# A change to a kernel

A Trainium2 kernel in Tile. Each change is traced through the code before it is run; then its result is given, and at the end why.

## The inputs

From the reference program:

~~~python
D_MODEL = 1024
BATCH = 1
SEQ = 512
DEPTH = 2
GRID_W = 64
CTX_LEN = 256
CONV_WIDTH = 512
CONV_K = 31
N_HEADS = 8
QK_DIM = 64
V_DIM = 2 * QK_DIM
ATTN_WIDTH = N_HEADS * V_DIM
QK_COLS = N_HEADS * 2 * QK_DIM
D_FF = 4 * D_MODEL
ROPE_BASE = 10000.0
N_FREQ_AXIS = QK_DIM // 4
Q_BLOCK = 128
EPS = 1e-6
CONV_OFF = 0
Q_OFF = CONV_OFF + 2 * CONV_WIDTH
K_OFF = Q_OFF + QK_COLS
V_OFF = K_OFF + QK_COLS
GATE_OFF = V_OFF + ATTN_WIDTH
IN_COLS = GATE_OFF + 2 * D_MODEL
kernel_name = "hybrid_conformer_diffattn_dit_block"
_drawn_inputs = setup_inputs
def setup_inputs(seed: int = 0) -> dict:
    key = jax.random.key(seed)
    ks = jax.random.split(key, 26)
    f = jnp.float32
    nrm = lambda k, shape, s: (jax.random.normal(k, shape, f) * s).astype(f)
    return {
        "x": nrm(ks[0], (BATCH, SEQ, D_MODEL), 1.0),
        "c": nrm(ks[1], (BATCH, D_MODEL), 1.0),
        "ctx": nrm(ks[2], (BATCH, CTX_LEN, D_MODEL), 1.0),
        "c_ctx": nrm(ks[3], (D_MODEL,), 1.0),
        "w_ada": nrm(ks[4], (DEPTH, D_MODEL, 6 * D_MODEL), 0.5 * D_MODEL ** -0.5),
        "b_ada": nrm(ks[5], (DEPTH, 6 * D_MODEL), 0.02),
        "norm1_g": 1.0 + nrm(ks[6], (DEPTH, D_MODEL), 0.02),
        "w_in": nrm(ks[7], (DEPTH, D_MODEL, IN_COLS), D_MODEL ** -0.5),
        "b_gate": nrm(ks[8], (DEPTH, 2 * D_MODEL), 0.02),
        "q_norm_g": 1.0 + nrm(ks[9], (DEPTH, QK_DIM), 0.02),
        "k_norm_g": 1.0 + nrm(ks[10], (DEPTH, QK_DIM), 0.02),
        "lam_q": nrm(ks[11], (DEPTH, 2, QK_DIM), 0.1),
        "lam_k": nrm(ks[12], (DEPTH, 2, QK_DIM), 0.1),
        "attn_norm_g": 1.0 + nrm(ks[13], (DEPTH, V_DIM), 0.02),
        "w_dw": nrm(ks[14], (DEPTH, CONV_K, CONV_WIDTH), CONV_K ** -0.5),
        "b_dw": nrm(ks[15], (DEPTH, CONV_WIDTH), 0.02),
        "conv_ln_g": 1.0 + nrm(ks[16], (DEPTH, CONV_WIDTH), 0.02),
        "conv_ln_b": nrm(ks[17], (DEPTH, CONV_WIDTH), 0.02),
        "w_conv_out": nrm(ks[18], (DEPTH, CONV_WIDTH, D_MODEL), CONV_WIDTH ** -0.5),
        "w_attn_out": nrm(ks[19], (DEPTH, ATTN_WIDTH, D_MODEL), ATTN_WIDTH ** -0.5),
        "w_out": nrm(ks[20], (DEPTH, D_MODEL, D_MODEL), D_MODEL ** -0.5),
        "norm2_g": 1.0 + nrm(ks[21], (DEPTH, D_MODEL), 0.02),
        "w_mlp1": nrm(ks[22], (DEPTH, D_MODEL, D_FF), D_MODEL ** -0.5),
        "w_mlp2": nrm(ks[23], (DEPTH, D_FF, D_MODEL), D_FF ** -0.5),
    }
def setup_inputs(seed=0):
    import zlib
    import numpy as np
    out = dict(_drawn_inputs(seed))
    spreads = {}
    factors = {'norm1_g': 8.0,
     'b_gate': 8.0,
     'q_norm_g': 8.0,
     'k_norm_g': 8.0,
     'lam_q': 6.775,
     'lam_k': 5.47,
     'attn_norm_g': 8.0,
     'b_dw': 8.0,
     'conv_ln_g': 8.0,
     'conv_ln_b': 8.0,
     'norm2_g': 4.277}
    for name, (base, spread) in spreads.items():
        noise = np.random.default_rng([zlib.crc32(name.encode()), seed]).standard_normal(out[name].shape)
        drawn = base * np.exp(spread * noise) if base else spread * noise
        out[name] = __import__('jax').numpy.asarray(drawn.astype(out[name].dtype))
    for name, factor in factors.items():
        out[name] = (out[name] * factor).astype(out[name].dtype)
    return out
~~~

## The kernel

This version passes the check below. Parts that the changes do not touch are left out, as marked.

~~~python
import math
from contextlib import ExitStack
import concourse.bass as bass
import concourse.tile as tile
from concourse import mybir
from concourse._compat import with_exitstack
F32 = mybir.dt.float32
F32R = mybir.dt.float32r
AF = mybir.ActivationFunctionType
ALU = mybir.AluOpType
AX = mybir.AxisListType
P = 128
D = 1024
KT = D // P
SEQ = 512
CTX = 256
NT = SEQ + CTX
NTT = NT // P
DEPTH = 2
H = 8
QK = 64
CW = 512
CT = CW // P
TAPS = 31
PAD = TAPS // 2
FF = 4096
EPS = 1e-6
Q_OFF = 2 * CW
K_OFF = Q_OFF + D
V_OFF = K_OFF + D
G_OFF = V_OFF + D
ZW = PAD + SEQ + PAD + CTX + PAD
ZC = PAD + SEQ + PAD
C_ID, C_ONE, C_COS, C_SIN, C_SGN, C_END = 0, 128, 256, 512, 768, 896
R_BADA, R_N1, R_N2, R_BG, R_BDW, R_LNG, R_LNB, R_ANG, R_C, R_CC, R_END = (
    0, 48, 56, 64, 80, 84, 88, 92, 93, 101, 109)
LAT = slice(0, SEQ)
CTXS = slice(SEQ, NT)
def f32(ap):
    return ap.bitcast(F32)
# ... lines 41 to 47 left out
):
    nc = tc.nc
    PSUM = bass.MemoryType.PSUM
    DRAM = bass.MemoryType.DRAM
    cpool = ctx.enter_context(tc.tile_pool(name="cpool", bufs=1))
    lpool = ctx.enter_context(tc.tile_pool(name="lpool", bufs=2))
    wpool = ctx.enter_context(tc.tile_pool(name="wpool", bufs=2))
    hpool = ctx.enter_context(tc.tile_pool(name="hpool", bufs=1))
    spool = ctx.enter_context(tc.tile_pool(name="spool", bufs=2))
    dpool = ctx.enter_context(tc.tile_pool(name="dpool", bufs=1, space=DRAM))
    psA = ctx.enter_context(tc.tile_pool(name="psA", bufs=2, space=PSUM))
    def mm_tile(name):
        return psA.tile([P, 512], F32, tag="mm", name=name)
    def split(hi, lo, src, lo_eng=None):
        nc.scalar.activation(out=hi, in_=src, func=AF.Copy)
        (lo_eng or nc.vector).tensor_tensor(out=lo, in0=src, in1=f32(hi), op=ALU.subtract)
    def raw_slab(src, name):
        r = state["tp"].tile([P, KT, 256], F32, tag="raw", name=name, bufs=state["nraw"])
        nc.sync.dma_start(r, src)
        return r
    def load_slab(src, name, shape=(KT, 256), lo_eng=None):
        r = state["tp"].tile([P, *shape], F32, tag="raw", name=f"r_{name}", bufs=state["nraw"])
        if isinstance(src, (list, tuple)):
            for dst, s in src:
                nc.sync.dma_start(r[:, :, dst], s)
        else:
            state["load"] = nc.sync.dma_start(r, src)
        hi = wpool.tile([P, *shape], F32R, tag="whi", name=f"h_{name}")
        lo = wpool.tile([P, *shape], F32R, tag="wlo", name=f"l_{name}")
# ... lines 77 to 80 left out
    def rows(src, col0, ncols):
        return src[:, col0 : col0 + ncols].rearrange("(k p) n -> p k n", p=P)
    def mm3(ps, st, mv, first, last):
        (sh, sl), (mh, ml) = st, mv
        nc.tensor.matmul(ps, sh, mh, start=first, stop=False)
        nc.tensor.matmul(ps, sh, ml, start=False, stop=False)
        nc.tensor.matmul(ps, sl, mh, start=False, stop=last)
    def fm_block(ps, w, m0, a, toks, nk=KT, lo_last=False):
        if lo_last:
# ... lines 90 to 100 left out
    cst = cpool.tile([P, C_END], F32, name="cst")
# ... lines 102 to 106 left out
    mhalf = cpool.tile([P, 8], F32, name="mhalf")
    nc.gpsimd.memset(mhalf, -0.5)
    xs_d = [dpool.tile([P, KT, NT], F32, name=f"xs_d{i}") for i in range(DEPTH)]
    at_d = [dpool.tile([H, P, NT], F32, name=f"at_d{i}") for i in range(DEPTH)]
    state = {}
    first = {}
    def qk_slab(i, h, lo_eng=None):
        return load_slab([(slice(0, P), rows(w_in[i], Q_OFF + h * P, P)),
                          (slice(P, 256), rows(w_in[i], K_OFF + h * P, P))], f"wqk{i}_{h}",
                         lo_eng=lo_eng)
    def v_slab(i, pr, lo_eng=None):
        return load_slab(rows(w_in[i], V_OFF + 256 * pr, 256), f"wv{i}_{pr}", lo_eng=lo_eng)
    def layer_params(i):
        L = {}
        mi = state["mi"]
        sm = state["tp"].tile([P, 512], F32, tag="t2k", bufs=3, name=f"sm{i}")
# ... lines 123 to 127 left out
        both = lpool.tile([P, 2, P], F32, tag="cols", name=f"cols{i}")
# ... lines 129 to 131 left out
        gr = lpool.tile([P, 2, QK], F32, tag="gr", name=f"gr{i}", bufs=1)
# ... lines 133 to 135 left out
        tC = lpool.tile([P, 4, 2, QK], F32, tag="tC", name=f"tC{i}", bufs=1)
        tS = lpool.tile([P, 4, 2, QK], F32, tag="tS", name=f"tS{i}", bufs=1)
# ... lines 138 to 149 left out
        lq = lpool.tile([2, QK], F32, tag="lq", name=f"lq{i}", bufs=1)
        lk = lpool.tile([2, QK], F32, tag="lk", name=f"lk{i}", bufs=1)
# ... lines 152 to 154 left out
        ls = lpool.tile([2, 1], F32, tag="ls", name=f"ls{i}", bufs=1)
# ... lines 156 to 159 left out
        nlam = lpool.tile([P, 1], F32, tag="nlam", name=f"nlam{i}")
        nc.vector.tensor_scalar(nlam, ps[:, 0:1], -lam_init, None, ALU.add)
        L["nlam"] = nlam
        ag = lpool.tile([P, 1], F32, tag="ag", name=f"ag{i}")
        nc.vector.tensor_scalar(ag, cols[:, R_ANG : R_ANG + 1], 1.0 - lam_init, None, ALU.mult)
        L["ag"] = ag
        L["ad"] = lpool.tile([P, 2, 48], F32, tag="ad", name=f"ad{i}")
        L["A1"] = lpool.tile([P, 2, KT], F32, tag="A1", name=f"A1{i}")
        L["A2"] = lpool.tile([P, 2, KT], F32, tag="A2", name=f"A2{i}")
        return L
    def ada_slab(i, L, s):
# ... lines 171 to 177 left out
        sb = state["tp"].tile([P, 512], F32, tag="t2k", bufs=3, name=f"adasb{i}_{s}")[:, :256]
# ... lines 179 to 192 left out
    def ada_gain(L, which, ks=slice(0, KT)):
        par, r0, nm = ((1, R_N1, "A1"), (4, R_N2, "A2"))[which]
        for s in range(2):
            nc.vector.scalar_tensor_tensor(
                out=L[nm][:, s, ks], in0=L["ad"][:, s, par * KT + ks.start : par * KT + ks.stop],
                scalar=1.0, in1=L["cols"][:, r0 + ks.start : r0 + ks.stop],
                op0=ALU.add, op1=ALU.mult)
    def rstd_bcast(colsum, n, scale, name, extra=None, eng=None):
        ms = spool.tile([P, 8], F32, tag="ms", name=f"ms_{name}")
# ... lines 202 to 208 left out
        dg = spool.tile([P, 4, P], F32, tag="dg", name=f"dg_{name}", bufs=1)
# ... lines 210 to 212 left out
    def bcast(ps, dg, n):
        nc.tensor.matmul(ps[:, : n * P], ones, dg[:, :n, :].rearrange("p t d -> p (t d)"),
                         start=True, stop=True)
    def norm_mod(xt, acc, toks, s, A, sh, hh, hl, name):
        mi = state["mi"]
        n = (toks.stop - toks.start) // P
        W = n * P
# ... lines 220 to 227 left out
        for k in range(KT):
            u = state["xp"].tile([P, 512], F32, tag="u", bufs=3, name=f"nu_{name}_{k}")
# ... lines 230 to 240 left out
    def sumsq(acc, xt, k, toks, name):
        if k == 0:
            nc.scalar.activation(out=acc[:, toks], in_=xt[:, k, toks], func=AF.Square)
        else:
            sq = state["xp"].tile([P, 512], F32, tag="u", bufs=3, name=f"nsq_{name}_{k}")
            W = toks.stop - toks.start
            nc.scalar.activation(out=sq[:, :W], in_=xt[:, k, toks], func=AF.Square)
            nc.vector.tensor_tensor(out=acc[:, toks], in0=acc[:, toks], in1=sq[:, :W], op=ALU.add)
    xpool = tc.tile_pool(name="xpool0", bufs=1, side="right", reuse_waits="tile")
    xp = xpool.__enter__()
    mpool = tc.tile_pool(name="mi0", bufs=2, space=PSUM)
    mp = mpool.__enter__()
    state["mi"] = lambda name: mp.tile([P, 512], F32, tag="mi", name=name)
    state["tp"], state["nraw"] = xp, 4
    XN = xp.tile([P, KT, NT], F32, tag="XN", name="XN0")
    X = xp.tile([P, KT, NT], F32, tag="X", name="X0")
    stp_ = tc.tile_pool(name="stage", bufs=4, reuse_waits="tile")
    stp = stp_.__enter__()
    xns = [stp.tile([P, D], F32, tag="xn", name=f"xn{t}", bufs=2) for t in range(NTT)]
    xrs = []
    for t in range(NTT):
        xr = stp.tile([P, D], F32, tag="xr", name=f"xr{t}", bufs=4)
        src = x[0, t * P : t * P + P, :] if t < 4 else ctx_in[0, (t - 4) * P : (t - 3) * P, :]
        nc.sync.dma_start(xr, src)
        xrs.append(xr)
        if t == 1:
            L = layer_params(0)
    w_qk = qk_slab(0, 0, nc.gpsimd)
    def flip(dst, src, t, name):
        for h in range(2):
            ps = mm_tile(f"{name}_{h}")
            for k in range(4):
                nc.tensor.transpose(ps[:, k * P : k * P + P],
                                    src[:, (4 * h + k) * P : (4 * h + k + 1) * P], ident)
            o = dst[:, 4 * h : 4 * h + 4, t * P : t * P + P]
            i_ = ps.rearrange("p (k d) -> p k d", k=4)
            if h == 0:
                nc.scalar.activation(out=o, in_=i_, func=AF.Copy)
            else:
                nc.vector.tensor_copy(o, i_)
    rs = spool.tile([P, 8], F32, tag="rs", name="rs", bufs=1)
# ... lines 282 to 290 left out
    cvec = cpool.tile([P, KT, 32], F32, name="cvec")
    nc.gpsimd.memset(cvec, 0.0)
    sg = spool.tile([P, 16], F32, tag="sg", name="sg", bufs=1)
# ... lines 294 to 298 left out
    hh = hpool.tile([P, KT, NT], F32R, tag="hh", name="h1h_0")
    hl = hpool.tile([P, KT, NT], F32R, tag="hl", name="h1l_0")
    ps_qk = [mm_tile(f"qk0_0_{t}") if t < 2 else
             mp.tile([P, 512], F32, tag="q0", name=f"qk0_0_{t}", bufs=4) for t in range(NTT)]
    def qk_part(k):
        for t in range(NTT):
            ts = slice(t * P, t * P + P)
            mm3(ps_qk[t][:, :256], (hh[:, k, ts], hl[:, k, ts]),
                (w_qk[0][:, k, :], w_qk[1][:, k, :]), k == 0, k == KT - 1)
# ... lines 308 to 328 left out
    def turn_tile(name):
        return mp.tile([P, 512], F32, tag="q0", name=name, bufs=4)
    for i in range(DEPTH):
        last = i == DEPTH - 1
        groups = [LAT] if last else [LAT, CTXS]
        halves = [slice(0, 256), slice(256, 512)] + ([] if last else [CTXS])
        qt_n = 4 if last else NTT
        nv = SEQ if last else NT
        cols = L["cols"]
        wi = w_in[i]
        qpool = tc.tile_pool(name=f"qpool{i}", bufs=2, side="right", reuse_waits="tile")
        qp = qpool.__enter__()
        apool = tc.tile_pool(name=f"apool{i}", bufs=2, reuse_waits="tile")
        ap = apool.__enter__()
        state["tp"], state["nraw"] = ap, 1
        def tp_tile(name):
            return pX.tile([P, 512], F32, tag="tp", name=name)
        def hst(k, t):
            s = slice(t * P, t * P + P)
            return hh[:, k, s], hl[:, k, s]
        zt = [None] * CT
        Z = None
        def conv_a(s):
            nonlocal Z
            if Z is None:
                Z = qp.tile([P, CT, ZW], F32, tag="qk", name=f"z{i}")
                for z0 in (0, PAD + SEQ, ZC + CTX):
                    nc.gpsimd.memset(Z[:, :, z0 : z0 + PAD], 0.0)
            w = load_slab(rows(wi, 256 * s, 256), f"wca{i}_{s}")
            for m in range(2):
                cc = 2 * s + m
                z = zt[cc] = Z[:, cc]
                for g in groups:
                    W = g.stop - g.start
                    ps = mm_tile(f"ca{i}_{cc}_{g.start}")
                    fm_block(ps[:, :W], w, m * P, lambda k: (hh[:, k], hl[:, k]), g)
                    z0 = PAD if g is LAT else ZC
                    nc.scalar.activation(out=z[:, z0 : z0 + W], in_=ps[:, :W], func=AF.Copy)
                    yield 5.3 if g is LAT else 2.7
        def conv_g(s):
            w = load_slab(rows(wi, CW + 256 * s, 256), f"wcg{i}_{s}")
            for m in range(2):
                cc = 2 * s + m
                for g in groups:
                    W = g.stop - g.start
                    ps = mm_tile(f"cg{i}_{cc}_{g.start}")
                    fm_block(ps[:, :W], w, m * P, lambda k: (hh[:, k], hl[:, k]), g)
                    z0 = PAD if g is LAT else ZC
                    sgt = ap.tile([P, 768], F32, tag="e0", name=f"sg{i}_{cc}_{g.start}", bufs=2)
                    nc.scalar.activation(out=sgt[:, :W], in_=ps[:, :W], func=AF.Sigmoid)
                    zz = zt[cc][:, z0 : z0 + W]
                    nc.vector.tensor_tensor(out=zz, in0=zz, in1=sgt[:, :W], op=ALU.mult)
                    yield 5.3 if g is LAT else 2.7
        wg = {}
        def gate_slab(half, s):
            wg[half, s] = load_slab(rows(wi, G_OFF + half * D + 256 * s, 256),
                                    f"wg{i}_{half}_{s}", lo_eng=nc.gpsimd)
        def conv_g1_ahead():
            g = conv_g(1)
            yield next(g)
            gate_slab(1, 0)
            yield from g
            gate_slab(1, 1)
        QKt, Vt = {}, {}
        hq = QK // 2
        def qk_head(h):
            pre = first.pop("ps") if h == 0 else []
            w = first.pop("w") if h == 0 else qk_slab(i, h)
            QA = qp.tile([P, 6, NT], F32R, tag="qk", name=f"qk{i}_{h}")
            QH, QL = QA[:, 0:4], QA[:, 4:6]
            R = ap.tile([P, NTT, 4], F32, tag="rqk", name=f"rqk{i}_{h}")
            QKt[h] = QH, QL, R
            def project(t):
                given = t < len(pre)
                ps = pre[t] if given else mm_tile(f"qk{i}_{h}_{t}")
                for k in range(0 if given else KT):
                    mm3(ps[:, :256], hst(k, t), (w[0][:, k], w[1][:, k]), k == 0, k == KT - 1)
                rw = ap.tile([P, 4, QK], F32, tag="rw", name=f"rw{i}_{h}_{t}", bufs=4)
                nc.scalar.activation(out=rw, in_=ps[:, :256].rearrange("p (g d) -> p g d", g=4),
                                     func=AF.Copy)
                sq = ap.tile([P, 4, QK], F32, tag="sc", name=f"sq{i}_{h}_{t}", bufs=4)
# ... lines 410 to 417 left out
                d = ap.tile([P, 4, 2, QK], F32, tag="dup", name=f"dup{i}_{h}_{t}", bufs=3)
                if t < 4:
                    a = ap.tile([P, 4, QK], F32, tag="sc", name=f"ra{i}_{h}_{t}", bufs=4)
                    b = ap.tile([P, 4, QK], F32, tag="sc", name=f"rb{i}_{h}_{t}", bufs=4)
                    v4 = rw.rearrange("p (s m) d -> p s m d", s=2)
                    bv = b.rearrange("p (s m) d -> p s m d", s=2)
                    nc.gpsimd.tensor_tensor(
                        out=a.rearrange("p (s m) d -> p s m d", s=2), in0=v4,
                        in1=L["tC"][:, t].unsqueeze(2).to_broadcast([P, 2, 2, QK]), op=ALU.mult)
                    for lo, o in ((0, hq), (hq, 0)):
                        nc.gpsimd.tensor_tensor(
                            out=bv[:, :, :, lo : lo + hq], in0=v4[:, :, :, o : o + hq],
                            in1=L["tS"][:, t, :, lo : lo + hq].unsqueeze(2)
                            .to_broadcast([P, 2, 2, hq]), op=ALU.mult)
                    nc.vector.tensor_tensor(
                        out=d, in0=a.unsqueeze(2).to_broadcast([P, 4, 2, QK]),
                        in1=b.unsqueeze(2).to_broadcast([P, 4, 2, QK]), op=ALU.add)
                else:
                    for s in range(2):
                        nc.gpsimd.tensor_tensor(
                            out=d[:, 2 * s : 2 * s + 2],
                            in0=rw[:, 2 * s : 2 * s + 2].unsqueeze(2).to_broadcast([P, 2, 2, QK]),
                            in1=L["gr"][:, s].unsqueeze(1).unsqueeze(1)
                            .to_broadcast([P, 2, 2, QK]), op=ALU.mult)
                return d
            def turn(t, d):
                nm = f"qkT{i}_{h}_{t}"
                tp = turn_tile(nm) if turn_tile else mm_tile(nm)
                for g in range(4):
                    nc.tensor.transpose(tp[:, g * P : g * P + P],
                                        d[:, g].rearrange("p a d -> p (a d)"), ident)
                tpv = tp.rearrange("p (g d) -> p g d", g=4)
                ts = slice(t * P, t * P + P)
                nc.scalar.activation(out=QH[:, :, ts], in_=tpv, func=AF.Copy)
                nc.vector.tensor_tensor(out=QL[:, :, ts], in0=tpv[:, 0:2],
                                        in1=f32(QH[:, 0:2, ts]), op=ALU.subtract)
                nc.vector.tensor_tensor(out=QH[QK:, 2:4, ts], in0=tpv[QK:, 2:4],
                                        in1=f32(QH[QK:, 2:4, ts]), op=ALU.subtract)
            def ctx_keys():
                ps = mm_tile(f"kc{i}_{h}")
                fm_block(ps[:, :CTX], w, P, lambda k: (hh[:, k], hl[:, k]), CTXS)
                kc = ap.tile([P, 4, QK], F32, tag="sc", name=f"kc{i}_{h}", bufs=4)
                kc = kc.rearrange("p g d -> p (g d)")
                nc.scalar.activation(out=kc, in_=ps[:, :CTX], func=AF.Copy)
                return kc
            def ctx_norm(kc):
                tp = mm_tile(f"kcT{i}_{h}")
                for j in range(2):
                    nc.tensor.transpose(tp[:, j * P : j * P + P], kc[:, j * P : j * P + P], ident)
                rw = ap.tile([P, 4, QK], F32, tag="rw", name=f"rwc{i}_{h}", bufs=4)
                nc.scalar.activation(out=rw, in_=tp[:, :256].rearrange("p (g d) -> p g d", g=4),
                                     func=AF.Copy)
                sq = ap.tile([P, 4, QK], F32, tag="sc", name=f"sqc{i}_{h}", bufs=4)
                nc.scalar.activation(out=sq, in_=rw, func=AF.Square)
                r = R[:, 4]
                nc.vector.tensor_reduce(out=r, in_=sq, axis=AX.X, op=ALU.add)
                nc.gpsimd.tensor_scalar(r, r, 64.0 * EPS, None, ALU.add)
                nc.gpsimd.tensor_tensor(out=r, in0=r, in1=mhalf[:, :4], op=ALU.pow)
                nc.vector.tensor_tensor(out=rw, in0=rw, in1=r.unsqueeze(2).to_broadcast([P, 4, QK]),
                                        op=ALU.mult)
                d = ap.tile([P, 4, 2, QK], F32, tag="dup", name=f"dupc{i}_{h}", bufs=3)
                nc.gpsimd.tensor_tensor(
                    out=d, in0=rw.unsqueeze(2).to_broadcast([P, 4, 2, QK]),
                    in1=L["gr"][:, 1].unsqueeze(1).unsqueeze(1).to_broadcast([P, 4, 2, QK]),
                    op=ALU.mult)
                return d
            def ctx_turn(d):
                tp = mm_tile(f"kcD{i}_{h}")
                for g in range(4):
                    nc.tensor.transpose(tp[:, g * P : g * P + P],
                                        d[:, g].rearrange("p a d -> p (a d)"), ident)
                tpv = tp.rearrange("p (j m d) -> p m j d", j=2, m=2)
                o = QH[:, 2:4, CTXS].rearrange("p m (j d) -> p m j d", j=2)
                nc.scalar.activation(out=o, in_=tpv, func=AF.Copy)
                nc.vector.tensor_tensor(out=o[QK:], in0=tpv[QK:], in1=f32(o[QK:]),
                                        op=ALU.subtract)
            done = []
            for t in range(qt_n):
                done.append((t, project(t)))
                yield 2.7
                if t >= 2:
                    turn(*done.pop(0))
                    yield 0.5
            if last:
                kc = ctx_keys()
                yield 2.7
                turn(*done.pop(0))
                yield 0.5
                d = ctx_norm(kc)
                yield 0.3
                late.append(lambda: turn(*done.pop(0)))
                late.append(lambda: ctx_turn(d))
            else:
                for _ in range(2):
                    late.append(lambda: turn(*done.pop(0)))
        late = []
        def with_late(gen):
            old, late[:] = list(late), []
            for c_ in gen:
                yield c_
                if old:
                    old.pop(0)()
                    yield 0.5
            for f_ in old:
                f_()
                yield 0.5
        def v_pair(pr):
            w = first.pop("v") if pr == 0 and "v" in first else v_slab(i, pr)
            vs = []
            for j in range(2):
                vs.append((ap.tile([P, NTT, P], F32R, tag="vh", name=f"vh{i}_{pr}_{j}", bufs=4),
                           ap.tile([P, NTT, P], F32R, tag="vl", name=f"vl{i}_{pr}_{j}", bufs=4)))
                Vt[2 * pr + j] = vs[j]
            for t in range(NTT):
                ps = mm_tile(f"v{i}_{pr}_{t}")
                for k in range(KT):
                    mm3(ps[:, :256], hst(k, t), (w[0][:, k, :], w[1][:, k, :]),
                        k == 0, k == KT - 1)
                for j in range(2):
                    split(vs[j][0][:, t, :], vs[j][1][:, t, :], ps[:, j * P : j * P + P])
                yield 2.7
        def attend(h):
            QH, QL, R = QKt[h]
            vh, vl = Vt[h]
            U = {}
            def scores(t):
                u, j = t // 2, t % 2
                lat = u < 2
                nk, kb = (NTT, 0) if lat else (2, 4)
                nkey = nk * P
                if j == 0:
                    ng = 2 if lat else 1
                    U[u] = dict(
                        nk=nk, kb=kb, gw=nk // ng,
                        wT=[[ap.tile([P, 3, 256], F32R, tag=tg, name=f"{tg}{i}_{h}_{u}_{g}",
                                     bufs=3) for tg in ("wth", "wtl")] for g in range(ng)],
                        es2=ap.tile([P, 2], F32, tag="es2", name=f"es2{i}_{h}_{u}"))
                nm = f"{i}_{h}_{t}"
                ts = slice(t * P, t * P + P)
                es = []
                st = ap.tile([P, 8], F32, tag="st", name=f"st{nm}", bufs=4)
                for m in range(2):
                    S = pS.tile([P, 768], F32, tag="S", name=f"S{nm}_{m}")
                    for lo, hi in ((0, 512), (512, 768)):
                        lo = max(lo, kb * P)
                        if hi <= lo:
                            continue
                        o = slice(lo - kb * P, hi - kb * P)
                        nc.tensor.matmul(S[:, o], QH[:, m, ts], QH[:, 2 + m, lo:hi],
                                         start=True, stop=False)
                        nc.tensor.matmul(S[:, o], QL[:, m, ts], QH[:, 2 + m, lo:hi],
                                         start=False, stop=True)
                    nc.vector.tensor_reduce(out=st[:, m : m + 1], in_=S[:, :nkey], axis=AX.X,
                                            op=ALU.max, negate=True)
                    nc.gpsimd.tensor_tensor(out=st[:, m : m + 1], in0=st[:, m : m + 1],
                                            in1=R[:, t, m : m + 1], op=ALU.mult)
                    e = ap.tile([P, 768], F32, tag=f"e{m}", name=f"e{m}{nm}", bufs=2 - m)
                    nc.scalar.activation(out=e[:, :nkey], in_=S[:, :nkey], func=AF.Exp,
                                         scale=R[:, t, m : m + 1], bias=st[:, m : m + 1],
                                         accum_out=st[:, 2 + m : 3 + m])
                    es.append(e)
                nc.vector.reciprocal(st[:, 4:5], st[:, 3:4])
                nc.vector.tensor_scalar(st[:, 5:6], st[:, 4:5], st[:, 2:3], L["nlam"],
                                        ALU.mult, ALU.mult)
                nc.gpsimd.tensor_tensor(out=st[:, 6:7], in0=st[:, 2:3], in1=st[:, 2:3],
                                        op=ALU.mult)
                nc.gpsimd.tensor_scalar(U[u]["es2"][:, j : j + 1], st[:, 6:7], EPS, None, ALU.mult)
                nc.vector.scalar_tensor_tensor(
                    out=es[0][:, :nkey], in0=es[1][:, :nkey], scalar=st[:, 5:6],
                    in1=es[0][:, :nkey], op0=ALU.mult, op1=ALU.add)
                W[t] = es[0]
            def turn(t):
                u, j = t // 2, t % 2
                wt, gw = W.pop(t), U[u]["gw"]
                js = slice(j * P, j * P + P)
                for g, (th, tl) in enumerate(U[u]["wT"]):
                    tp = tp_tile(f"wT{i}_{h}_{t}_{g}")
                    for q in range(gw):
                        kk = g * gw + q
                        nc.tensor.transpose(tp[:, q * P : q * P + P],
                                            wt[:, kk * P : kk * P + P], ident)
                    split(th[:, :gw, js], tl[:, :gw, js],
                          tp[:, : gw * P].rearrange("p (q d) -> p q d", q=gw))
            def values(u):
                d = U[u]
                nk, kb, gw = d["nk"], d["kb"], d["gw"]
                av = pX.tile([P, 512], F32, tag="av", name=f"av{i}_{h}_{u}")
                for kk in range(nk):
                    th, tl = d["wT"][kk // gw]
                    q = kk % gw
                    mm3(av[:, :256], (vh[:, kb + kk, :], vl[:, kb + kk, :]),
                        (th[:, q, :], tl[:, q, :]), kk == 0, kk == nk - 1)
                sq = ap.tile([P, 256], F32, tag="osq", name=f"osq{i}_{h}_{u}", bufs=1)
                nc.scalar.activation(out=sq, in_=av[:, :256], func=AF.Square)
                uo = ap.tile([P, 256], F32, tag="uo", name=f"uo{i}_{h}_{u}")
                nc.scalar.activation(out=uo, in_=av[:, :256], func=AF.Copy, scale=L["ag"])
                d["sq"], d["uo"], d["av"] = sq, uo, av
            def finish1(u):
                d = U[u]
                pc = d["av"][:, 256:258]
                for j in range(2):
                    nc.tensor.matmul(pc[:, j : j + 1], d["sq"][:, j * P : j * P + P],
                                     ones[:, 0:1], start=True, stop=True)
                d["dg"] = rstd_bcast(pc, 2, 1.0 / P, f"o{i}_{h}_{u}", extra=d["es2"],
                                     eng=nc.gpsimd)
            def finish2(u):
                d = U.pop(u)
                rb = d["av"]
                bcast(rb, d["dg"], 2)
                nc.vector.tensor_tensor(out=d["uo"], in0=d["uo"], in1=rb[:, :256], op=ALU.mult)
                nc.sync.dma_start(at_d[i][h, :, 256 * u : 256 * u + 256], d["uo"])
            W = {}
            nt = qt_n
            todo = []
            for t in range(nt):
                scores(t)
                yield 2.7 if t < 4 else 0.9
                todo.append((0.7 if t < 4 else 0.25, turn, t))
                if t % 2:
                    todo += [(2.0 if t < 4 else 0.7, values, t // 2), (0.45, finish1, t // 2),
                             (0.45, finish2, t // 2)]
                if t == 0:
                    continue
                for _ in range(2):
                    if len(todo) > 1:
                        c_, f_, a_ = todo.pop(0)
                        f_(a_)
                        yield c_
            carry.extend(todo)
        carry = []
        def drain(gen):
            for _ in gen:
                pass
        def chain_(*gens):
            for g in gens:
                yield from g
        def with_carry(gen):
            old, carry[:] = list(carry), []
            for n, cst_ in enumerate(gen):
                yield cst_
                for _ in range(2):
                    if old:
                        c_, f_, a_ = old.pop(0)
                        f_(a_)
                        yield c_
            for c_, f_, a_ in old:
                f_(a_)
                yield c_
        def rest_of(steps):
            for c_, f_, a_ in steps:
                f_(a_)
                yield c_ + 1.0
        def merge(main, fill, ratio):
            due = 0.0
            for cst_ in main:
                due += cst_ * ratio
                while fill is not None and due > 0:
                    try:
                        due -= next(fill)
                    except StopIteration:
                        fill = None
            if fill is not None:
                drain(fill)
        def part(gen, n):
            for _ in range(n):
                c_ = next(gen, None)
                if c_ is None:
                    return
                yield c_
        head0, v0 = qk_head(0), v_pair(0)
        if last:
            drain(part(head0, 2))
            drain(part(v0, 1))
            for _ in range(2):
                drain(part(head0, 1))
                drain(part(v0, 1))
                drain(part(head0, 1))
            drain(part(v0, 1))
            drain(part(head0, 2))
            drain(part(v0, 1))
            drain(part(head0, 1))
            drain(part(v0, 1))
        else:
            drain(part(head0, 2))
            drain(part(v0, 2))
            for _ in range(NTT - 2):
                drain(part(head0, 1))
                drain(part(v0, 1))
                drain(part(head0, 1))
        drain(head0)
        drain(v0)
        turn_tile = None
        for pl in early:
            pl.__exit__(None, None, None)
        pspool = tc.tile_pool(name=f"psS{i}", bufs=2, space=PSUM, reuse_waits="tile")
        pS = pspool.__enter__()
        psx = tc.tile_pool(name=f"psX{i}", bufs=1, space=PSUM, reuse_waits="tile")
        pX = psx.__enter__()
        att_cost = 18.6 if last else 23.5
        vgen = None
        for h in range(H):
            fill, fc = [], 0.0
            if h + 1 < H:
                qk = qk_head(h + 1)
                if h == 0 and late:
                    qk = with_late(qk)
                    drain(part(qk, 4))
                fill.append(qk)
                fc += 17.0
            rest, rc = iter(()), 2.0
            if h < 6:
                if h % 2 == 0:
                    vgen = v_pair(h // 2 + 1)
                rest = part(vgen, 3 if h % 2 == 0 else 4)
                rc = 8.1
            if h == H - 1:
                rest = chain_(conv_a(0), conv_a(1), conv_g(0), conv_g1_ahead())
                rc = 24.0 if last else 38.0
            fill.append(with_late(rest))
            fc += rc
            main = with_carry(attend(h))
            if h == H - 1:
                main = chain_(main, rest_of(carry))
            merge(main, chain_(*fill), fc / att_cost)
        for pl in (psx, pspool, apool):
            pl.__exit__(None, None, None)
        gpool = tc.tile_pool(name=f"gpool{i}", bufs=1, reuse_waits="tile")
        gp = gpool.__enter__()
        state["tp"], state["nraw"] = gp, 2
        mcp = tc.tile_pool(name=f"psC{i}", bufs=2, space=PSUM, reuse_waits="tile")
        mc = mcp.__enter__()
        mip = tc.tile_pool(name=f"psM{i}", bufs=4, space=PSUM, reuse_waits="tile")
        mi_ = mip.__enter__()
        state["mi"] = lambda name: mi_.tile([P, 512], F32, tag="mi", name=name)
        def ps_for(g, name):
            if g.start:
                return mc.tile([P, 512], F32, tag="mc", name=name)
            return mm_tile(name)
        def g3(name, dt=F32):
            return gp.tile([P, NT], dt, tag="g3", name=name, bufs=16)
        wdc = L["wdc"]
        CV = nv if last else SEQ + PAD + CTX
        CA = qp.tile([P, CT, SEQ + PAD + CTX], F32, tag="qk", name=f"cacc{i}")
        ca = [CA[:, cc] for cc in range(CT)]
        def taps():
            for cc in range(CT):
                for t in range(TAPS):
                    wcol = wdc[:, t * CT + cc : t * CT + cc + 1]
                    if t == 0:
                        nc.vector.tensor_scalar(ca[cc][:, :CV], zt[cc][:, 0:CV], wcol,
                                                cols[:, R_BDW + cc : R_BDW + cc + 1],
                                                ALU.mult, ALU.add)
                    else:
                        nc.vector.scalar_tensor_tensor(
                            out=ca[cc][:, :CV], in0=zt[cc][:, t : t + CV], scalar=wcol,
                            in1=ca[cc][:, :CV], op0=ALU.mult, op1=ALU.add)
                    yield
        tap = taps()
        def some_taps(n):
            for _ in range(n):
                next(tap, None)
        ga, gc = [None] * KT, [None] * KT
        for half, lst in ((1, ga), (0, gc)):
            for s in range(4):
                if (half, s) not in wg:
                    gate_slab(half, s)
                w = wg.pop((half, s))
                for m in range(2):
                    mb = 2 * s + m
                    t = g3(f"g{i}_{half}_{mb}")
                    lst[mb] = t
                    for g in groups:
                        W = g.stop - g.start
                        ps = ps_for(g, f"gt{i}_{half}_{mb}_{g.start}")
                        fm_block(ps[:, :W], w, m * P, lambda k: (hh[:, k], hl[:, k]), g)
                        bcol = R_BG + half * KT + mb
                        nc.scalar.activation(out=t[:, g], in_=ps[:, :W], func=AF.Sigmoid,
                                             bias=cols[:, bcol : bcol + 1])
                    some_taps(8)
                    if m == 0 and not state.get("ada_done"):
                        ada_slab(i, L, 8 + 4 * half + s)
        cgr = [(0, SEQ, 0)] + ([] if last else [(SEQ + PAD, CTX, SEQ)])
        CH = qp.tile([P, CT, NT], F32R, tag="qk", name=f"ch{i}")
        def layer_norm():
            bank, vs = {}, {}
            for a0, W, t0 in cgr:
                mu = bank[t0] = state["mi"](f"ln{i}_{t0}")
                for cc in range(CT):
                    nc.tensor.matmul(mu[:, :W], ones, ca[cc][:, a0 : a0 + W],
                                     start=cc == 0, stop=cc == CT - 1)
                v = vs[t0] = gp.tile([P, 512], F32, tag="t2k", bufs=3, name=f"vs{i}_{t0}")
                for cc in range(CT):
                    dd = ca[cc][:, a0 : a0 + W]
                    nc.vector.scalar_tensor_tensor(out=dd, in0=mu[:, :W], scalar=-1.0 / CW, in1=dd,
                                                   op0=ALU.mult, op1=ALU.add)
                    if cc == 0:
                        nc.scalar.activation(out=v[:, :W], in_=dd, func=AF.Square)
                    else:
                        sq = gp.tile([P, 512], F32, tag="ar", bufs=3, name=f"csq{i}_{t0}_{cc}")
                        nc.scalar.activation(out=sq[:, :W], in_=dd, func=AF.Square)
                        nc.vector.tensor_tensor(out=v[:, :W], in0=v[:, :W], in1=sq[:, :W],
                                                op=ALU.add)
            yield
            dg = {}
            for a0, W, t0 in cgr:
                n, pc = W // P, bank[t0]
                for t in range(n):
                    nc.tensor.matmul(pc[:, t : t + 1], vs[t0][:, t * P : t * P + P], ones[:, 0:1],
                                     start=True, stop=True)
                dg[t0] = rstd_bcast(pc[:, :n], n, 1.0 / CW, f"cv{i}_{t0}")
            yield
            for a0, W, t0 in cgr:
                rb = bank[t0]
                bcast(rb, dg[t0], W // P)
                for cc in range(CT):
                    dd = ca[cc][:, a0 : a0 + W]
                    g_c = cols[:, R_LNG + cc : R_LNG + cc + 1]
                    b_c = cols[:, R_LNB + cc : R_LNB + cc + 1]
                    nc.vector.scalar_tensor_tensor(out=dd, in0=dd, scalar=g_c, in1=rb[:, :W],
                                                   op0=ALU.mult, op1=ALU.mult)
                    sgt = gp.tile([P, 512], F32, tag="ar", bufs=3, name=f"cs{i}_{t0}_{cc}")
# ... lines 839 to 843 left out
        for g in groups:
            W = g.stop - g.start
            per = 512 // W
            for h in range(0, H, per):
                r = gp.tile([P, 512], F32, tag="t2k" if h // per % 2 else "ar", bufs=3,
# ... lines 849 to 851 left out
        for s in range(4):
# ... lines 853 to 855 left out
            for g in groups:
                W = g.stop - g.start
# ... lines 858 to 863 left out
            if s == 0:
                drain(tap)
                ln = layer_norm()
            next(ln, None)
        CL = hpool.tile([P, KT, NT], F32R, tag="hl", name=f"cl{i}")
        for cc in range(CT):
# ... lines 870 to 873 left out
        for s in range(2):
# ... lines 875 to 879 left out
            for m in range(4):
                mb = 4 * s + m
                for g in groups:
                    W = g.stop - g.start
# ... lines 884 to 889 left out
                for g in groups:
                    rr[g.start] = gp.tile([P, 512], F32, tag="ar", bufs=3,
# ... lines 892 to 904 left out
        xpool = tc.tile_pool(name=f"xpool{i + 1}", bufs=1, side="right", reuse_waits="tile")
        xp = xpool.__enter__()
        X = xp.tile([P, KT, NT], F32, tag="X", name=f"X{i + 1}")
        acc = xp.tile([P, NT], F32, tag="acc", name=f"acc{i}_2")
# ... lines 909 to 911 left out
        def residual(mb, g, ps, gate):
            W = g.stop - g.start
            s = int(g.start >= SEQ)
            nc.vector.scalar_tensor_tensor(
                out=X[:, mb, g], in0=ps[:, :W], scalar=gate[:, s, mb : mb + 1], in1=X[:, mb, g],
                op0=ALU.mult, op1=ALU.add)
        def out_block(w, s, g, m, hidden, gate, nm, stats):
            mb = 2 * s + m
            W = g.stop - g.start
            ps = ps_for(g, f"{nm}_{mb}_{g.start}")
            fm_block(ps[:, :W], w, m * P, hidden, g)
            residual(mb, g, ps, gate)
            if stats:
                sumsq(acc, X, mb, g, f"s{nm}_{g.start}")
# ... lines 926 to 946 left out
        h2h = hpool.tile([P, KT, NT], F32R, tag="hh", name=f"h2h{i}")
        h2l = hpool.tile([P, KT, NT], F32R, tag="hl", name=f"h2l{i}")
        def norm2(g):
            norm_mod(X, acc, g, int(g.start >= SEQ), L["A2"], sh2, h2h, h2l, f"n2_{i}_{g.start}")
        w1 = {}
        def mlp1_slab(cch, s):
            w1[cch, s] = load_slab(rows(w_mlp1[i], 1024 * cch + 256 * s, 256),
                                   f"w1_{i}_{cch}_{s}", lo_eng=nc.gpsimd if not last and cch + s < 2 else None)
        out_slabs(lambda s: load_slab(rows(w_out[i], 256 * s, 256), f"wo{i}_{s}"),
                  lambda k: (mh[k], ml[k]), gate1, f"o{i}", norm2, None,
                  (lambda: mlp1_slab(0, 0), lambda: mlp1_slab(0, 1)))
        if not last:
            Ln = layer_params(i + 1)
            acc = xp.tile([P, NT], F32, tag="acc", name=f"acc{i}_3")
            ada_todo = list(range(24))
            hh = hpool.tile([P, KT, NT], F32R, tag="hh", name=f"h1h_{i + 1}")
            hl = hpool.tile([P, KT, NT], F32R, tag="hl", name=f"h1l_{i + 1}")
        for cch in range(4):
            fh, fl = [None] * KT, [None] * KT
            def hidden(w, mb, m, g):
                W = g.stop - g.start
                ps = ps_for(g, f"f{i}_{cch}_{mb}_{g.start}")
                fm_block(ps[:, :W], w, m * P, lambda k: (h2h[:, k], h2l[:, k]), g)
                r = gp.tile([P, 512], F32, tag="ar", bufs=3, name=f"fr{i}_{cch}_{mb}_{g.start}")
                nc.scalar.activation(out=r[:, :W], in_=ps[:, :W], func=AF.Relu)
                nc.scalar.activation(out=fh[mb][:, g], in_=r[:, :W], func=AF.Square)
                nc.gpsimd.tensor_tensor(out=r[:, :W], in0=r[:, :W], in1=r[:, :W], op=ALU.mult)
                nc.vector.tensor_tensor(out=fl[mb][:, g], in0=r[:, :W], in1=f32(fh[mb][:, g]),
                                        op=ALU.subtract)
# ... lines 976 to 978 left out
            for s0 in ((0, 2), (2, 3), (3, 4)) if cch == 0 else ((n, n + 1) for n in range(4)):
                for s in range(*s0):
                    if (cch, s) not in w1:
                        mlp1_slab(cch, s)
                ws = {s: w1.pop((cch, s)) for s in range(*s0)}
                for g in halves if cch == 0 and s0[0] == 0 else groups:
                    for s in range(*s0):
                        for m in range(2):
                            hidden(ws[s], 2 * s + m, m, g)
                if not last and ada_todo:
                    for _ in range(*s0):
                        ada_slab(i + 1, Ln, ada_todo.pop(0))
            fin = cch == 3
            if fin and not last:
                ada_gain(Ln, 0)
            def norm1(g):
                if g is CTXS:
                    qk_start()
                norm_mod(X, acc, g, int(g.start >= SEQ), Ln["A1"], Ln["ad"][:, :, 0:KT], hh, hl,
                         f"n1_{i + 1}_{g.start}")
            def qk_start():
                w = first["w"]
                ps = first["ps"] = [(mm_tile if t < 2 else state["mi"])(f"qk{i + 1}_0_{t}")
                                    for t in range(4)]
                for k in range(KT):
                    for t in range(4):
                        ts = slice(t * P, t * P + P)
                        mm3(ps[t][:, :256], (hh[:, k, ts], hl[:, k, ts]),
                            (w[0][:, k, :], w[1][:, k, :]), k == 0, k == KT - 1)
            def after(s):
                if not last and ada_todo:
                    ada_slab(i + 1, Ln, ada_todo.pop(0))
                if fin and not last:
                    nc.sync.dma_start(xs_d[i + 1][:, 2 * s : 2 * s + 2, :],
                                      X[:, 2 * s : 2 * s + 2, :])
                if fin and last:
                    for t in range(4):
# ... lines 1016 to 1019 left out
                        ot = gp.tile([P, 512], F32, tag="t2k", bufs=3, name=f"ot{s}_{t}")
# ... lines 1021 to 1026 left out
            out_slabs(
# ... lines 1028 to 1030 left out
                lambda k: (fh[k], fl[k]), gate2, f"r{i}_{cch}",
                norm1 if fin and not last else None, after,
                (lambda: first.update(w=qk_slab(i + 1, 0, nc.gpsimd)),
                 lambda: first.update(v=v_slab(i + 1, 0, nc.gpsimd))) if fin and not last else ())
        if not last:
            while ada_todo:
                ada_slab(i + 1, Ln, ada_todo.pop(0))
            state["ada_done"] = True
            ada_gain(Ln, 1)
            L = Ln
# ... lines 1041 to 1045 left out
_INS = ['x', 'c', 'ctx', 'c_ctx', 'w_ada', 'b_ada', 'norm1_g', 'w_in', 'b_gate', 'q_norm_g',
        'k_norm_g', 'lam_q', 'lam_k', 'attn_norm_g', 'w_dw', 'b_dw', 'conv_ln_g', 'conv_ln_b',
        'w_conv_out', 'w_attn_out', 'w_out', 'norm2_g', 'w_mlp1', 'w_mlp2']
_OUTS = [((1, SEQ, D), 'float32')]
# ... lines 1050 to 1069 left out
def _small(g):
    import numpy as np
    a = np.zeros((DEPTH, P, 2, P), np.float32)
    for i in range(DEPTH):
        for r, v in ((R_BADA, g["b_ada"][i]), (R_N1, g["norm1_g"][i]), (R_N2, g["norm2_g"][i]),
                     (R_BG, g["b_gate"][i]), (R_BDW, g["b_dw"][i]), (R_LNG, g["conv_ln_g"][i]),
                     (R_LNB, g["conv_ln_b"][i]), (R_ANG, g["attn_norm_g"][i]),
                     (R_C, g["c"][0]), (R_CC, g["c_ctx"])):
            rows = v.reshape(-1, P)
            a[i, r : r + len(rows), 0] = rows
        a[i, : TAPS * CT, 1] = g["w_dw"][i].reshape(TAPS * CT, P)
    return a
def kernel(**inputs):
    import numpy as _np
    import concourse.bacc as _bacc
    import concourse.tile as _tile
    from concourse import mybir as _mybir
    from concourse.bass_utils import run_bass_kernel_spmd as _run
    nc = _bacc.Bacc("TRN2", target_bir_lowering=False, num_devices=1)
    arrays, args = {}, []
# ... lines 1090 to 1092 left out
    for name, a in given.items():
        arrays[f"in_{name}_dram"] = a
        args.append(nc.dram_tensor(f"in_{name}_dram", a.shape, _mybir.dt.from_np(a.dtype), kind="ExternalInput").ap())
    for i, (shape, dtype) in enumerate(_OUTS):
        dt = _mybir.dt.from_np(_np.dtype(dtype))
        args.append(nc.dram_tensor(f"out_{i}_dram", shape, dt, kind="ExternalOutput").ap())
# ... lines 1099 to 1104 left out
~~~

## The check

Each version is built for the chip and then run in the instruction-level simulator with its race detector on. The run must end, and the outputs must be finite and agree with the reference within bounds. A version can fail by a data race, a semaphore race, a deadlock, NaN or inf, wrong values, a read of memory that it has not written, or a refusal by the build. The simulator fills memory that was never written with NaN and refuses most reads of bytes that still belong to an earlier tile. Tile gives a tile its slot at its first write; tiles of one tag take their slots in the order in which the code first writes them, while other ready work may be reordered; a deadlock over slots is found when the kernel is built. The race detector takes semaphore waits and drains, with what follows from them, as order. Queue order serves between TensorE's matmuls and transposes, except in the row-tile case below; on another engine it does not order a compute instruction's write after an earlier compute instruction's read, whatever the distance. It also counts as data races, when nothing orders them, two engines on one PSUM bank and 32-partition quadrant, reads included; two matmuls from different row tiles of one tiling mode into one bank and quadrant; and two Pool instructions in which different Q7 cores both read or both write the same 16 partitions, the cores being counted from each operand's start partition. A wait on an engine's compute instruction covers its earlier compute instructions. Most reads of SBUF or PSUM bytes last written under another tensor's name are refused, padding included.

## Change 1, to the kernel above

~~~diff
--- before.py
+++ after.py
@@ -512,15 +512,22 @@
                     late.append(lambda: turn(*done.pop(0)))
         late = []
         def with_late(gen):
-            old, late[:] = list(late), []
             for c_ in gen:
                 yield c_
-                if old:
-                    old.pop(0)()
+                if late:
+                    late.pop(0)()
                     yield 0.5
-            for f_ in old:
-                f_()
+            while late:
+                late.pop(0)()
                 yield 0.5
+        def weave(a, b, every):
+            n = 0
+            for c_ in a:
+                yield c_
+                n += c_ > 2
+                if c_ > 2 and n % every == 0:
+                    yield next(b, 0.0)
+            yield from b
         def v_pair(pr):
             w = first.pop("v") if pr == 0 and "v" in first else v_slab(i, pr)
             vs = []
@@ -716,29 +723,28 @@
         att_cost = 18.6 if last else 23.5
         vgen = None
         for h in range(H):
-            fill, fc = [], 0.0
-            if h + 1 < H:
-                qk = qk_head(h + 1)
-                if h == 0 and late:
-                    qk = with_late(qk)
-                    drain(part(qk, 4))
-                fill.append(qk)
-                fc += 17.0
-            rest, rc = iter(()), 2.0
+            fc = 2.0
+            rest = iter(())
             if h < 6:
                 if h % 2 == 0:
                     vgen = v_pair(h // 2 + 1)
                 rest = part(vgen, 3 if h % 2 == 0 else 4)
-                rc = 8.1
+                fc = 8.1
             if h == H - 1:
                 rest = chain_(conv_a(0), conv_a(1), conv_g(0), conv_g1_ahead())
-                rc = 24.0 if last else 38.0
-            fill.append(with_late(rest))
-            fc += rc
+                fc = 24.0 if last else 38.0
+            rest = with_late(rest)
+            if h + 1 < H:
+                qk = qk_head(h + 1)
+                if h == 0:
+                    qk = with_late(qk)
+                    drain(part(qk, 4))
+                rest = weave(qk, rest, 2)
+                fc += 17.0
             main = with_carry(attend(h))
             if h == H - 1:
                 main = chain_(main, rest_of(carry))
-            merge(main, chain_(*fill), fc / att_cost)
+            merge(main, rest, fc / att_cost)
         for pl in (psx, pspool, apool):
             pl.__exit__(None, None, None)
         gpool = tc.tile_pool(name=f"gpool{i}", bufs=1, reuse_waits="tile")
~~~

### Trace

1. Hunks in order.
 (a) `with_late`: the snapshot `old, late[:] = list(late), []` goes. The shared list `late` is now tested after every step of the wrapped generator and emptied by a closing `while late`.
 (b) New `weave(a, b, every)`: after every second step of `a` that costs more than 2, one `next(b, 0.0)`. When `a` ends, `yield from b`.
 (c) The head loop: `rest = with_late(rest)`. `qk_head(h + 1)` is woven with it (`every` = 2) instead of chained before it, and `merge` gets `rest`.
 Touched through order only: tags `qk` (2 slots, `qp`), `dup` (3), `vh`/`vl` (4), `whi`/`wlo` (2), PSUM tag `mm` (2 banks). No shape, index or operand changes.

2. `with_late` around `qk`, h = 0, layer 0. `qk_head(0)` left two closures in `late` through `for _ in range(2): late.append(lambda: turn(*done.pop(0)))`. `drain(part(qk, 4))` gives: project 0 of head 1, turn 4 of head 0, project 1, turn 5 of head 0. So `late` is empty before `attend(0)` is stepped. Each closure pops the `done` of its own `qk_head` call, so heads cannot mix. At the end of `qk_head(1)` two entries are appended, and the closing `while late` of this same wrapper runs them. Head 1 therefore has all its token tiles turned before h = 1. This trip closes.

3. `weave` at h = 1, layer 0. `qk_head(2)` has `qt_n` = 6, so six yields of 2.7 and, from t = 2, yields of 0.5. `n` reaches 2, 4, 6, so `b` is stepped three times. `b` is `with_late(part(vgen, 4))`, and `vgen` has three of its six tiles left.
 The third `next(b)` leaves `b` suspended at its `yield c_`, not finished. Then `a` runs turn 3, yields 0.5, appends turns 4 and 5 to `late`, and ends. `yield from b` resumes behind `yield c_`: `if late` pops turn 4. The fourth `next(gen, None)` is None, the loop ends, and `while late` pops turn 5. Head 2 is complete.
 For even h up to 4, `part(vgen, 3)` gives the same three steps and the same suspension (at h = 0, two steps in the weave and the third afterwards). So heads 1 to 6 are complete before their `attend`.

4. Weight slots. Can three weight pairs now be live in `whi`/`wlo`? At h = 0 the pair of `qk_slab(0, 1)` and that of `v_slab(0, 1)` are live together: two. At h = 1 `qk_slab(0, 2)` is loaded while the v pair is in use, but head 1's pair has had its last matmul. At h = 2 the v pair is done and `qk_slab(0, 3)` takes a free slot, followed by the next v pair. Never more than two.

5. `vh`/`vl` with 4 slots. Can the earlier v step stand before its release in a cycle? At h = 2 the list `carry` of `attend(1)` holds turn 4, turn 5, values 2, finish1 2, finish2 2 (15 items, 10 popped). `fc` is 25.1 and the ratio 25.1/23.5, about 1.07. After `scores(0)`, `due` is 2.9 and two projects run. After `scores(1)`, `due` is positive again and the fill gives the first step of `v_pair(2)`, which first writes `vh` of heads 4 and 5. Head 5 takes head 1's slot, and head 1 is still read by `values(2)`, which is written afterwards.
 That split must wait for `values(2)`. The matmuls of `values(2)` need `wT` tiles from turns 4 and 5, already written in the code, and the `av` bank, freed by the earlier `finish2`. None of these needs the waiting split, and other ready work may be reordered ahead of it. The waiting `ps` holds one of two `mm` banks, which `values` does not use. No cycle shows.

6. `dup` with 3 slots. In a head, tile t's `d` is turned after project t + 2, so three are live at most, and two remain in `late`. They are turned before the next head's third project wherever step 3 holds. This count fits.

7. Now h = 6, where the wrapped `rest` is `iter(())`. Here `h < 6` is false and `h == H - 1` is false, so `b = with_late(iter(()))`. `h + 1 < H` holds, so `qk = qk_head(7)`, unwrapped, and `rest = weave(qk, rest, 2)`.
 - Project 0 of head 7: n = 1.
 - Project 1: n = 2, so `next(b, 0.0)`. The body starts, the `for` has no item, `while late` finds an empty list, and the generator returns. `next` gives 0.0. `b` is now finished.
 - n = 4 and n = 6: 0.0 again.
 - `a` ends: turn 3, then two closures appended to `late` (turns 4 and 5 of head 7).
 - `yield from b`: a finished generator gives nothing. `late` keeps both closures.
 `merge` closes with `drain(fill)`, which cannot help, since the fill is exhausted. In the code before the change, `chain_` started `with_late(rest)` only after `qk_head(7)` had ended, so its snapshot held both turns and the trailing loop ran them.

8. Does anything run those turns before head 7's tile is read? At h = 7, `rest = with_late(chain_(conv_a(0), ...))` and there is no `qk`. `merge(main, rest, ...)` takes its first item from `main`, that is `with_carry(attend(7))`, which runs `scores(0)` before any `next(fill)`. The first pop of `late` comes only after the first yield of `conv_a(0)`.
 `scores(0)`: `u = 0`, `lat` true, `kb = 0`, and the pairs are (0, 512) and (512, 768). The second pair does `nc.tensor.matmul(S[:, o], QH[:, m, ts], QH[:, 2 + m, lo:hi], ...)` with `lo:hi` = 512:768.
 Who writes `QH[:, 2:4, 512:768]` of `qk0_7`? In layer 0 only `turn`, with `ts` = 512:640 for t = 4 and 640:768 for t = 5. Both are still in `late`. The tile `QA` got its slot at turn 0, so these columns are bytes of a slot in a 2-slot ring, last written under head 5's name.

9. Could Tile order the late turns ahead of that read? The read comes first in the code, so the dependence tracked is a write after a read: the turns wait for the matmul. The matmul has no writer to wait for, so it reads head 5's leftover keys in `qk0_5`'s bytes. The check refuses such a read. No reorder rescues it, since the late writes follow the reads on every schedule.

10. Remaining places. `Z` (tag `qk`) is first written in `conv_a(0)` after `scores(0)` of head 7 and takes head 6's slot. Head 6's scores are all written by then, and carried turns and values read no `QH`. In layer 1 the same lapse would occur: `qk_head(7)` has five steps above 2 (four projects and `ctx_keys`), so `b` dies at n = 2 and turn 3 and `ctx_turn` stay behind. `project` and `qk_head` are partly left out, but the yields, appends and pops that decide are printed.

11. Weighing. Steps 2 to 6 leave no fault in heads 0 to 6. Steps 7 and 8 give a certain fault in layer 0: `attend(7)` reads key columns 512 to 767 of `qk0_7` before anything has written them under that name. A race or a wrong value would be seen only if that read were let through. The expected failure is a refused read of bytes still holding another tile's data.

Verdict before the run: it reads memory that it has not written, or goes out of bounds (chance of passing: 3 in 100).

### Result

The version read memory that it had not written, or went out of bounds.

~~~text
RuntimeError: Attempt to read data for sbuf tensor qk0_7_5127 (id: 566) accessed memory that's potentially conflicting with
  - qk0_5_3759 (line 397, id: 411)
~~~

## Trying a fix

Steps 7 and 8 found this. At h = 6 the fill's `with_late(iter(()))` dies before `qk_head(7)` appends its two turns, so `attend(7)` reads `qk0_7` in the slot last written as `qk0_5`. The repair must empty `late` after `weave` ends, whatever became of `b`.

~~~diff
--- before.py
+++ after.py
@@ -740,5 +740,5 @@
                     qk = with_late(qk)
                     drain(part(qk, 4))
-                rest = weave(qk, rest, 2)
+                rest = chain_(weave(qk, rest, 2), with_late(iter(())))
                 fc += 17.0
             main = with_carry(attend(h))
~~~

`chain_` steps the second `with_late` only when `weave`, and with it `qk_head(h + 1)`, has ended, and `merge` drains the fill before the next head. Both turns of head 7, and in layer 1 its turn 3 and `ctx_turn`, then precede `attend(7)`. For other heads `late` is already empty and nothing is added. The added turns take `mm` tiles as before. The remaining risk is a second fault behind this read, for instance in the earlier v steps, which passed the build. Chance of passing: 93 in 100.

The patched version passed the check.

The run confirms the forecast: the drain behind `weave` puts the remaining turns before `attend(7)`, and no second fault shows. The patch cures the fault and keeps the interleaving that the change set out to add. The layer 1 lapse lies at the same line and needs no other place mended. The patched version was not run on a chip.

## Why change 1 failed

The deciding rule, that most reads of bytes last written under another tensor's name are refused, comes from the check; the code shows which write is missing. A chip would be harmed: the scores of head 7's first query tiles would use head 5's context keys (not run).

The trace in hindsight. The verdict before the run was right, by the real cause, and steps 7 and 8 decided it. The message bears out step 8's slot claim.

Step 9 is false in "The matmul has no writer to wait for": its stationary operand `QH[:, m, ts]`, with t = 0, is written by turn 0. Only the key columns lack a writer, so the finding stands.

The recounts agree: 15 items with 10 popped, 25.1/23.5, five costly steps in layer 1's `qk_head(7)`. The layer 1 lapse of step 10 is real in the code, though the failing run names only layer 0; the patched version lacks it. That version's pass also settles for itself the slot questions of steps 4 to 6: no deadlock arises there.

To carry over. When a generator that drains a shared list is interleaved with the producer instead of chained behind it, check each trip on which its own items, if it has any, can run out first: it may finish before the producer appends.
